# A change to a kernel

A Trainium2 kernel in raw Bass. Each change is traced through the code before it is run; then its result is given, and at the end why.

## The inputs

From the reference program:

~~~python
D_MODEL = 1024
BATCH = 1
SEQ = 512
DEPTH = 2
DEC_BATCH = 8
DEC_SEQ = 8
PAST_LEN = 4096
PAGE_SIZE = 128
HEAD_DIM = 64
H_A = 8
H_B = 8
H_C = D_MODEL // HEAD_DIM
D_A = H_A * HEAD_DIM
D_B = H_B * HEAD_DIM
D_C = H_C * HEAD_DIM
LORA_W = 64
LORA_A = 64
LORA_G = 128
RW_SPLITS = (D_A, 2 * D_A, 3 * D_A, 3 * D_A + LORA_W, 3 * D_A + LORA_W + LORA_A)
RW_COLS = 3 * D_A + LORA_W + LORA_A + LORA_G
FOX_COLS = 3 * D_B + H_B
EVEN_COLS = RW_COLS + FOX_COLS
ODD_COLS = 3 * D_C
D_FF = 4 * D_MODEL
DIL_PAIRS = ((128, 1), (512, 4), (2048, 16))
MAX_WINDOW = max(w for w, _ in DIL_PAIRS)
Q_BLOCK = 128
ROPE_THETA = 10000.0
NORM_EPS = 1e-6
LNX_EPS = 64e-5
ATTN_SCALE = HEAD_DIM ** -0.5
N_EVEN = (DEPTH + 1) // 2
N_ODD = DEPTH // 2
f32 = jnp.float32
kernel_name = "rwkv7_fox_dilated_hybrid_step"
~~~

The reference program's inputs, by name, type and shape:

~~~text
x_prompt: float32 [1, 512, 1024]
x_sample: float32 [8, 8, 1024]
cache_fox_k: float32 [1, 320, 128, 8, 64]
cache_fox_v: float32 [1, 320, 128, 8, 64]
cache_fox_logf: float32 [1, 320, 128, 8]
state_rwkv_wkv: float32 [1, 8, 8, 64, 64]
state_rwkv_shift: float32 [1, 8, 1792]
state_dil_k: float32 [1, 8, 2048, 16, 64]
state_dil_v: float32 [1, 8, 2048, 16, 64]
page_table: int32 [8, 32]
c_prompt: float32 [1, 1024]
c_sample: float32 [8, 1024]
ada_w: float32 [2, 2, 1024, 3072]
ada_b: float32 [2, 2, 3072]
norm_pre: float32 [2, 2, 1024]
norm_post: float32 [2, 2, 1024]
mlp_up: float32 [2, 1024, 4096]
mlp_down: float32 [2, 4096, 1024]
ev_w_in: float32 [1, 1024, 3336]
ev_w_out: float32 [1, 1024, 1024]
rw_mu: float32 [1, 1792]
rw_w0: float32 [1, 512]
rw_w2: float32 [1, 64, 512]
rw_a0: float32 [1, 512]
rw_a2: float32 [1, 64, 512]
rw_g2: float32 [1, 128, 512]
rw_k_k: float32 [1, 512]
rw_k_a: float32 [1, 512]
rw_r_k: float32 [1, 8, 64]
rw_lnx_w: float32 [1, 512]
rw_lnx_b: float32 [1, 512]
fox_b_f: float32 [1, 8]
od_w_in: float32 [1, 1024, 3072]
od_w_out: float32 [1, 1024, 1024]
~~~

## The kernel

This version passes the check below. Parts that the changes do not touch are left out, as marked.

~~~python
from contextlib import ExitStack
import numpy as np
import concourse.bass as bass
from concourse import mybir
P = 128
D = 1024
KC = D // P
NPR = 512
NSEQ, NNEW = 8, 8
NDEC = NSEQ * NNEW
TOK = NPR + NDEC
HALF = TOK // 2
NTILE = NPR // P
HD = 64
DA = 512
RWC, FXC, ODC = 14, 12, 24
RW_COLS = RWC * P
PAGES, PAGE = 32, 128
FF = 4096
DILT = 10
WIN = 2048
SCALE = HD ** -0.5
NEG = -1e30
NW = 4
# ... lines 25 to 30 stand in the diff
AX = mybir.AxisListType
RMAX = bass.bass_isa.ReduceOp.max
RADD = bass.bass_isa.ReduceOp.add
ds = bass.ds
def shape_constants():
    i = np.arange(P)
    a, b = i[:, None], i[None, :]
    one = lambda m: m.astype(np.float32)
    common = {
        "ident": one(a == b),
        "ones": np.ones((P, P), np.float32),
        "blockones": one(a // HD == b // HD),
# ... lines 43 to 53 left out
    seq, t = r // NNEW, r % NNEW
    later8 = np.zeros((P, NDEC))
    later8[:NDEC] = (seq[:, None] == seq[None, :]) & (t[:, None] > t[None, :])
    common["later8"] = later8
    own = np.zeros((P, NSEQ))
    own[:NDEC] = seq[:, None] == np.arange(NSEQ)[None, :]
    common["own"] = own
    mask_new = np.zeros((P, NDEC))
    mask_new[:NDEC] = np.where((seq[:, None] == seq[None, :]) & (t[:, None] <= t[None, :]), 0, NEG)
# ... lines 63 to 95 left out
    keys = dilated_keys()
# ... lines 97 to 114 left out
    def __init__(self, eng, sem, start=0):
        self.eng, self.sem, self.base, self.n = eng, sem, start, 0
# ... lines 117 to 124 left out
def build_trunk(nc, I, O):
# ... lines 126 to 128 left out
    def sem(name):
        count[0] += 1
        live.append(nc.alloc_semaphore(name=f"{name}_{count[0]}"))
        return live[-1]
# ... lines 133 to 145 left out
    def sb(scope, name, shape, dt=F32):
        count[0] += 1
        return scope.enter_context(nc.sbuf_tensor(f"{name}_{count[0]}", shape, dt))
    bank = [top.enter_context(nc.psum_tensor(f"bank{i}", [P, 512], F32)) for i in range(8)]
# ... lines 150 to 154 left out
    yT = sb(top, "yT", [P, KC, TOK])
    wring = [sb(top, f"wring{i}", [P, KC, P]) for i in range(NW)]
    cst = sb(top, "cst", [P, width(at_c)])
    C = {k: cst[:, o:o + n] for k, (o, n) in at_c.items()}
# ... lines 159 to 169 left out
    ident = C["ident"]
# ... lines 171 to 173 left out
    def wait_apart(eng, s, value):
        eng.wait_ge(s, value)
        eng.sem_inc(passed, 1)
    w_loaded = [sem(f"w_loaded{i}") for i in range(NW)]
    w_free = sem("w_free")
    def cols_of(w, first=0):
# ... lines 180 to 213 left out
    def load_and_turn():
        with ExitStack() as sc:
# ... lines 216 to 222 left out
            turned, vec_out, x_out, sig_ok, silu_ok, sct_ok = (sem(n) for n in ("turned", "vec_out", "x_out", "sig_ok", "silu_ok", "sct_ok"))
# ... lines 224 to 322 left out
    def rms_of(src):
        sq_even, sq_odd, sum_ok, std_ok, rstd_ok = (sem(n) for n in ("sq_even", "sq_odd", "sum_ok", "std_ok", "rstd_ok"))
# ... lines 325 to 334 left out
                    last = nc.tensor.matmul(bank[h][:, 0:HALF], C["ones"], hT[:, k, h * HALF:(h + 1) * HALF], start=(k == 0), stop=(k == KC - 1))
# ... lines 336 to 373 left out
    def add_to_stream(sub):
        on_act, on_pe, on_dve, rstd_ok = rms_of(yT)
        dstep, pstep, normed = sem("res_dve"), sem("res_pool"), sem("normed")
        G = 24 * sub + 16
        own = {"dve": (0, 1, 2, 3, 4), "pool": (5, 6, 7)}
# ... lines 379 to 477 left out
    def turn_rows(jobs, extra=None):
        turned, a_out, d_out = sem("row_turned"), sem("row_a"), sem("row_d")
        groups = []
        for src, c0, n, rows in jobs:
# ... lines 482 to 484 left out
        with nc.Block() as block:
# ... lines 486 to 504 left out
            def _(dve):
                for g, (src, c0, q, t, rows) in enumerate(groups):
                    if g % 2 == 1:
                        m = P if t < NTILE else NDEC
                        dve.wait_ge(turned, g + 1)
# ... lines 510 to 514 left out
    def store(eng, dst, src):
        n_stored[0] += 1
        eng.dma_start(dst, src).then_inc(stored, 16)
    def all_stored(eng):
        eng.wait_ge(stored, 16 * n_stored[0])
    def store_rows(rows, prompt_out, sample_out, wait=True):
# ... lines 521 to 525 left out
    def attend_prompt(npairs, qT, kT, vrows, chunk0, bias_mms):
        with ExitStack() as sc:
# ... lines 528 to 533 left out
            copied, score_ok, max_ok, exp_ok, inv_ok, norm_ok, pt_ok, ptc_ok, o_ok, oc_ok = (
                sem(n) for n in ("copied", "score_ok", "max_ok", "exp_ok", "inv_ok", "norm_ok", "pt_ok", "ptc_ok", "o_ok", "oc_ok"))
# ... lines 536 to 538 left out
            with nc.Block() as block:
                @block.gpsimd
                def _(pool):
                    pool.sem_inc(oc_ok, 0) if False else None
                @block.tensor
                def _(pe):
                    with pe.Fori(0, loops) as i:
                        def scores(u):
                            s, hp, qt = units[u]
# ... lines 548 to 550 left out
                            if u >= 4:
                                pe.wait_ge(exp_ok, i * NU + (u - 3))
# ... lines 553 to 555 left out
                            bias_mms(pe, b, i * 4 + 2 * s + hp, qt, n).then_inc(score_ok, 1)
                        def turn(u):
                            s, hp, qt = units[u]
                            pe.wait_ge(norm_ok, i * NU + u + 1)
                            if u >= 2:
                                pe.wait_ge(ptc_ok, i * NU + (u - 1))
                            for kt in range(qt + 1):
                                last = nc.tensor.transpose(bank[4 + u % 2][:, kt * P:(kt + 1) * P], prob[u % 3][:, kt * P:(kt + 1) * P], ident)
                            last.then_inc(pt_ok, 1)
                        def values(u):
                            s, hp, qt = units[u]
                            pe.wait_ge(ptc_ok, i * NU + u + 1)
                            if u >= 2:
                                pe.wait_ge(oc_ok, i * NU + (u - 1))
                            for kt in range(qt + 1):
                                last = nc.tensor.matmul(bank[6 + u % 2][64 * hp:64 * hp + 64, 0:P], VP[s][:, kt, 64 * hp:64 * hp + 64],
                                                        probT[u % 2][:, kt * P:(kt + 1) * P], start=(kt == 0), stop=(kt == qt))
                            last.then_inc(o_ok, 1)
# ... lines 574 to 585 left out
                def _(dve):
                    with dve.Fori(0, loops) as i:
                        for s in range(2):
                            pr = i * 2 + s
                            for dst, src in ((QP[s], qT), (KP[s], kT)):
                                nc.vector.tensor_scalar(dst[:, :], src[:, ds(pr, 1), 0:NPR].rearrange("p a n -> p (a n)"),
                                                        SCALE if dst is QP[s] else 1.0, None, ALU.mult).then_inc(copied, 1)
                            nc.vector.tensor_copy(VP[s][:, :, :], vrows[:, 0:NTILE, ds(pr * P, P)]).then_inc(copied, 1)
                        def maximum(u):
                            s, hp, qt = units[u]
                            dve.wait_ge(score_ok, i * NU + u + 1)
                            nc.vector.tensor_reduce(nmx[:, u % 4:u % 4 + 1], bank[u % 4][:, 0:P * (qt + 1)], AX.X, ALU.max, negate=True).then_inc(max_ok, 1)
                        def normalise(u):
                            s, hp, qt = units[u]
                            dve.wait_ge(exp_ok, i * NU + u + 1)
                            nc.vector.reciprocal(rinv[:, u % 4:u % 4 + 1], rsum[:, u % 4:u % 4 + 1]).then_inc(inv_ok, 1)
                            dve.wait_ge(inv_ok, i * NU + u + 1)
                            nc.vector.tensor_scalar(prob[u % 3][:, 0:P * (qt + 1)], prob[u % 3][:, 0:P * (qt + 1)], rinv[:, u % 4:u % 4 + 1], None,
                                                    ALU.mult).then_inc(norm_ok, 1)
                        def out(u):
                            s, hp, qt = units[u]
                            dve.wait_ge(o_ok, i * NU + u + 1)
                            dst = yT[64 * hp:64 * hp + 64, ds(i * 2 + (chunk0 + s), 1), qt * P:(qt + 1) * P].rearrange("p a n -> p (a n)")
                            nc.vector.tensor_copy(dst, bank[6 + u % 2][64 * hp:64 * hp + 64, 0:P]).then_inc(oc_ok, 1)
# ... lines 610 to 620 left out
                def _(act):
                    with act.Fori(0, loops) as i:
                        def exponent(u):
                            s, hp, qt = units[u]
                            act.wait_ge(max_ok, i * NU + u + 1)
                            if u >= 3:
                                act.wait_ge(pt_ok, i * NU + (u - 2))
                            nc.scalar.activation(prob[u % 3][:, 0:P * (qt + 1)], bank[u % 4][:, 0:P * (qt + 1)], ACT.Exp,
                                                 bias=nmx[:, u % 4:u % 4 + 1], accum_out=rsum[:, u % 4:u % 4 + 1]).then_inc(exp_ok, 1)
                        def copy_turned(u):
                            s, hp, qt = units[u]
                            act.wait_ge(pt_ok, i * NU + u + 1)
                            if u >= 2:
                                act.wait_ge(o_ok, i * NU + (u - 1))
                            nc.scalar.copy(probT[u % 2][:, 0:P * (qt + 1)], bank[4 + u % 2][:, 0:P * (qt + 1)]).then_inc(ptc_ok, 1)
                        exponent(0)
                        exponent(1)
                        for u in range(NU):
# ... lines 639 to 659 stand in the diff
                        body(g)
                else:
                    for g in range(first, NG):
                        body(g)
            def pipeline(eng, step):
                step(0, 0)
                with eng.Fori(0, nv // 2 - 1) as i:
                    step(i * 2 + 1, 1)
                    step(i * 2 + 2, 0)
                step(nv - 1, 1)
# ... lines 670 to 745 stand in the diff
                        scores(vs, par)
                        if type(vs) is int and vs == 0:
                            return
# ... lines 749 to 765 stand in the diff
                            act.wait_ge(sub_ok, vs)
                            st = ST[1 - par]
                            nc.scalar.activation(st[:, :, :], st[:, :, :], ACT.Exp).then_inc(exp_ok, 1)
                        if keys:
                            body(0, H, G)
                            groups(act, 1, body)
                    pipeline(act, step)
# ... lines 773 to 813 stand in the diff
                                                    ALU.add).then_inc(new_out, 1)
                            dve.wait_ge(sc_out, vs * (2 * NG) + (2 * NG + 2))
# ... lines 816 to 845 stand in the diff
            @block.vector
            def _(dve):
                nc.vector.memset(dst[:, :, :, :], 0.0).then_inc(zero, 1)
                dve.wait_ge(zero, 1)
                for half in range(halves):
                    for j in range(4):
                        for hp in range(2):
                            r = slice(64 * hp, 64 * hp + 64)
                            n[0] += 1
# ... lines 855 to 863 stand in the diff
            nbias = sb(outer, "nbias", [NDEC, NSEQ, 8, 8])
            lfrows = sb(outer, "lfrows", [P, 5, 8])
            with ExitStack() as sc:
                qkvT = sb(sc, "qkvT", [P, FXC, TOK])
                krows = sb(sc, "krows", [P, 5, 512])
                vrows = sb(sc, "vrows", [P, 5, 512])
                lf = sb(sc, "lf", [8, TOK])
                t1, t2 = sb(sc, "lf1", [8, TOK]), sb(sc, "lf2", [8, TOK])
                ncum = sb(sc, "ncum", [8, NPR])
                csel = sb(sc, "csel", [8, 8, NPR])
                f_mm, z_ok, e_ok, f_d = sem("f_mm"), sem("z_ok"), sem("e_ok"), sem("f_d")
                def f_pe(pe):
# ... lines 876 to 880 left out
                def f_dve(dve):
                    st = Steps(dve, f_d)
                    dve.wait_ge(f_mm, 1)
                    for h in range(2):
                        nc.vector.tensor_scalar(lf[:, h * HALF:(h + 1) * HALF], bank[4 + h][0:8, 0:HALF], bf_sb[:, 0:1], None, ALU.add).then_inc(z_ok, 1)
# ... lines 886 to 888 left out
                    st(nc.vector.tensor_tensor(lf[:, :], t1[:, :], t2[:, :], ALU.subtract))
                    st(nc.vector.tensor_tensor_scan(ncum[:, :], C["ones"][0:8, 0:1].to_broadcast([8, NPR]), lf[:, 0:NPR], 0.0, ALU.mult, ALU.add))
                    st(nc.vector.scalar_tensor_tensor(csel[:, :, :], ncum[:, :].unsqueeze(1).to_broadcast([8, 8, NPR]), -1.0,
                                                      C["sel8"][0:8, :].unsqueeze(2).to_broadcast([8, 8, NPR]), ALU.mult, ALU.mult))
# ... lines 893 to 901 left out
                def pe_extra(pe):
# ... lines 903 to 907 left out
                    nc.tensor.matmul(bank[5][0:NDEC, 0:8], C["later8"][0:NDEC, :], lfrows[0:NDEC, 4, :], start=True, stop=True).then_inc(nb_ok, 1)
                def dve_extra(dve):
# ... lines 910 to 913 left out
                    nc.vector.tensor_tensor(nbias[:, :, :, :].rearrange("p b h q -> p b h q"),
                                            bank[5][0:NDEC, 0:8].unsqueeze(1).unsqueeze(3).to_broadcast([NDEC, NSEQ, 8, 8]),
                                            C["mask_new"][0:NDEC, :].rearrange("p (b q) -> p b q", b=NSEQ).unsqueeze(2).to_broadcast([NDEC, NSEQ, 8, 8]),
                                            ALU.add).then_inc(new_c, 1)
                    nc.vector.tensor_copy(KNEW[:, :, :], qkvT[:, 4:8, NPR:TOK]).then_inc(new_c, 1)
                    nc.vector.tensor_copy(VNEW[:, :], vrows[0:NDEC, 4, :]).then_inc(new_c, 1) if False else None
# ... lines 920 to 925 left out
                with nc.Block() as block:
                    @block.vector
                    def _(dve):
                        nc.vector.tensor_copy(VNEW[:, :], vrows[0:NDEC, 4, :]).then_inc(vn, 1)
                        dve.wait_ge(vn, 1)
                def bias_mms(pe, b, head, qt, n):
                    nc.tensor.matmul(b[:, 0:n], C["ones"][0:8, :], csel[:, ds(head, 1), 0:n].rearrange("p a n -> p (a n)"), start=False, stop=False)
# ... lines 933 to 938 left out
            with ExitStack() as sc:
# ... lines 940 to 943 left out
                own_ok, t_ok, t_out, r_ok, r_out = (sem(n) for n in ("own_ok", "t_ok", "t_out", "r_ok", "r_out"))
                src = I["cache_fox_logf"][0].rearrange("n p h -> n (p h)")
                with nc.Block() as block:
                    @block.sync
                    def _(sp):
                        with sp.Fori(0, NSEQ // 2) as i:
                            for s in range(2):
                                wait_apart(sp, t_ok, i * 2 + (s + 1))
                                for p in range(PAGES):
                                    page = sp.value_load(pt_sb[0:1, ds(i * (2 * PAGES) + s * PAGES + p, 1)], min_val=0, max_val=319)
                                    sp.dma_start(lfp[s][p:p + 1, :], src[ds(page, 1), :]).then_inc(lf_in[s], 16)
                    @block.tensor
                    def _(pe):
                        pe.sem_inc(t_ok, 2)
                        pe.wait_ge(own_ok, 1)
# ... lines 959 to 971 left out
                                nc.tensor.matmul(o, C["ones"], lft[s][:, :, PAGES:2 * PAGES], start=False, stop=False)
                                nc.tensor.matmul(o, C["ones"][0:NDEC, :],
                                                 lown[:, ds(b, 1), :].rearrange("p a h -> p (a h)").unsqueeze(2).to_broadcast([NDEC, 8, PAGES]),
                                                 start=False, stop=True).then_inc(r_ok, 1)
                    @block.vector
                    def _(dve):
                        dve.sem_inc(t_out, 2)
                        dve.sem_inc(r_out, 2)
                        nc.vector.tensor_tensor(lown[:, :, :], lfrows[0:NDEC, 4, :].unsqueeze(1).to_broadcast([NDEC, NSEQ, 8]),
                                                C["own"][0:NDEC, :].unsqueeze(2).to_broadcast([NDEC, NSEQ, 8]), ALU.mult).then_inc(own_ok, 1)
                        with dve.Fori(0, NSEQ // 2) as i:
                            for s in range(2):
# ... lines 984 to 987 left out
                                nc.vector.tensor_copy(decay[:, ds(b, 1), :, :].rearrange("p a h g -> p (a h g)"), bank[2 + s][:, 0:256]).then_inc(r_out, 1)
            def load_page(cache):
                src = I[cache][0].rearrange("n p h d -> n p (h d)")
                def load(sp, vs, par, tile, slot, dst, done):
                    page = sp.value_load(pt_sb[0:1, ds(vs * PAGES + tile, 1)], min_val=0, max_val=319)
                    sp.dma_start(dst[:, :], src[ds(page, 1), :, :].rearrange("a p n -> p (a n)")).then_inc(done, 16)
                return load
            def bias_of(vs, t0, n):
# ... lines 996 to 999 left out
    def rwkv():
        with ExitStack() as sc:
# ... lines 1002 to 1064 left out
            with nc.Block() as block:
# ... lines 1066 to 1085 left out
                def _(pe):
                    pe.wait_ge(th, 2)
                    for j, (kind, c) in enumerate(jobs):
# ... lines 1089 to 1091 left out
                        src = (tw, p[64:128, 12, :], tg)[kind]
# ... lines 1093 to 1108 left out
            halves = [(c, h, slice(h * HALF, (h + 1) * HALF)) for c in range(4) for h in range(2)]
# ... lines 1110 to 1167 left out
            X = pfl[:, 1024:2048].rearrange("p (h t) -> p h t", h=8)
# ... lines 1169 to 1254 left out
            def prompt_chunks(t):
                rr, ro, uu, uo, ss, so, yy, yo = (sem(n) for n in ("rr", "ro", "uu", "uo", "ss", "so", "yy", "yo"))
                s1_ = sem("s1_")
                with nc.Block() as block:
                    @block.tensor
                    def _(pe):
                        for q in range(2):
# ... lines 1262 to 1267 left out
                            for pr in range(4):
                                nc.tensor.matmul(bank[4 * q][r, pr * P:(pr + 1) * P], e[:, pr, 0, cols], sbd[:, pr, :], start=True, stop=False,
                                                 skip_group_check=True)
# ... lines 1271 to 1284 left out
                            for h in range(8):
                                pr, hb, hc = h // 2, slice(64 * (h % 2), 64 * (h % 2) + 64), slice(h * 64, h * 64 + 64)
                                if h % 2 == 0:
                                    nc.tensor.matmul(bank[4 * q + 3][:, pr * 64:pr * 64 + 64], sbd[:, pr, :], e[:, pr, 1, cols], start=True, stop=False,
                                                     skip_group_check=True)
# ... lines 1290 to 1325 left out
    def sample_chunks(env):
        p, d, e, bonus, am, XT, row, rsb, nU, sT, pend = (env[k] for k in ("p", "d", "e", "bonus", "am", "XT", "row", "rsb", "nU", "sT", "pend"))
        pfl = flat(p)
        halves = env["halves"]
# ... lines 1330 to 1337 left out
        with nc.Block() as block:
# ... lines 1339 to 1400 left out
            def _(dve):
# ... lines 1402 to 1411 left out
                nc.vector.tensor_tensor(e[:, :, 0, cols], bank[5][:, 0:256].rearrange("p (a t) -> p a t", a=4), sxt[:, :, 1, :], ALU.add).then_inc(y_o, 1)
                own = C["own"][0:NDEC, :].unsqueeze(2).to_broadcast([NDEC, NSEQ, 64])
# ... lines 1414 to 1421 left out
                for a in range(4):
                    nc.vector.tensor_tensor(s0T[:, a, :, :], bank[a][:, :].rearrange("p (b v) -> p b v", b=NSEQ), s0T[:, a, :, :], ALU.add).then_inc(st_a, 1)
                dve.wait_ge(st_a, 4)
                for a in range(4):
                    nc.vector.tensor_tensor(s0T[:, a, :, :], s0T[:, a, :, :], pend[:, a, 8:16].unsqueeze(2).to_broadcast([P, NSEQ, 64]), ALU.mult).then_inc(st_o, 1)
# ... lines 1427 to 1435 left out
        with nc.Block() as block:
# ... lines 1437 to 1442 left out
            def _(pe):
                for c in range(4):
                    for h in range(2):
                        last = nc.tensor.matmul(bank[2 * c + h][:, 0:HALF], C["blockones"], y[:, c, h * HALF:(h + 1) * HALF], start=True, stop=True)
                last.then_inc(m_ok, 1)
                pe.wait_ge(sq, 9)
                for c in range(4):
                    for h in range(2):
                        last = nc.tensor.matmul(bank[2 * c + h][:, 0:HALF], C["blockones"], z[:, c, h * HALF:(h + 1) * HALF], start=True, stop=True)
                last.then_inc(v_ok, 1)
            @block.scalar
            def _(act):
                act.wait_ge(v_ok, 1)
                for c, h, cs_ in halves:
                    nc.scalar.activation(z[:, c, cs_], bank[2 * c + h][:, 0:HALF], ACT.Sqrt, bias=eps_lnx, scale=1.0 / HD).then_inc(sd_ok, 1)
            @block.vector
            def _(dve):
                dve.wait_ge(m_ok, 1)
                for c, h, cs_ in halves:
                    nc.vector.scalar_tensor_tensor(y[:, c, cs_], bank[2 * c + h][:, 0:HALF], -1.0 / HD, y[:, c, cs_], ALU.mult, ALU.add).then_inc(sq, 1)
                dve.wait_ge(sq, 8)
                nc.vector.tensor_tensor(z, y, y, ALU.mult).then_inc(sq, 1)
                dve.wait_ge(sd_ok, 8)
                st = Steps(dve, fin)
                st(nc.vector.reciprocal(z, z))
                st(nc.vector.tensor_tensor(y, y, z, ALU.mult))
                for c in range(4):
                    st.go(nc.vector.tensor_scalar(y[:, c, :], y[:, c, :], vec[:, V_LW + c:V_LW + c + 1], vec[:, V_LB + c:V_LB + c + 1], ALU.mult, ALU.add))
                st.settle()
                st(nc.vector.tensor_tensor(y, y, bonus[:, :, :], ALU.add))
                st(nc.vector.tensor_tensor(yT[:, 0:4, :], yT[:, 0:4, :], y, ALU.mult))
    def dilated():
# ... lines 1475 to 1481 stand in the diff
            with nc.Block() as block:
                @block.sync
                def _(sp):
                    sp.dma_start(oc_[:, :], I["cst_odd"]).then_inc(oc_in, 16)
                    sp.wait_ge(oc_in, 16)
            with ExitStack() as sc:
                qkvT = sb(sc, "qkvTd", [P, ODC, TOK])
                project(ODIN, hT, *plain_copies(qkvT))
                sw_ok, sin_ok, cos_ok, rot = (sem(n) for n in ("sw_ok", "sin_ok", "cos_ok", "rot"))
                with nc.Block() as block:
                    @block.tensor
                    def _(pe):
# ... lines 1494 to 1505 left out
                    def _(dve):
                        for c in range(16):
# ... lines 1508 to 1511 left out
                            for h in range(2):
                                cs_ = slice(h * HALF, (h + 1) * HALF)
# ... lines 1514 to 1516 left out
                            nc.vector.tensor_tensor(qkvT[:, c, :], qkvT[:, c, :], t, ALU.add).then_inc(rot, 1)
# ... lines 1518 to 1529 left out
                with nc.Block() as block:
                    @block.vector
                    def _(dve):
                        nc.vector.tensor_copy(KNEW[:, :, :], qkvT[:, 8:16, NPR:TOK]).then_inc(nw, 1)
                        nc.vector.tensor_copy(VNEW[:, :], vrows[0:NDEC, 4, :]).then_inc(nw, 1)
# ... lines 1535 to 1542 left out
            def load_tile(name):
                src = I[name][0].rearrange("b w h d -> b w (h d)")
                early = src.rearrange("b (g r) n -> b g r n", r=16)
                def load(sp, vs, par, tile, slot, dst, done):
                    b = (vs - par) // 2 if type(vs) is int else None
                    seq = b if b is not None else seq_of(vs, par)
# ... lines 1549 to 1553 left out
                    sp.dma_start(dst[:, :], a).then_inc(done, 16)
# ... lines 1555 to 1569 left out
    with top:
# ... lines 1571 to 1576 left out
        with nc.Block() as block:
            @block.vector
            def _(dve):
                nc.vector.tensor_copy(yT[:, :, :], hT[:, :, :]).then_inc(swap_back, 1)
# ... lines 1581 to 1588 left out
        with nc.Block() as block:
            @block.vector
            def _(dve):
                nc.vector.tensor_copy(yT[:, :, :], hT[:, :, :]).then_inc(swap_back, 1)
# ... lines 1593 to 1626 left out
~~~

## The check

Each version is built for the chip and then run in the instruction-level simulator with its race detector on. The run must end, and the outputs must be finite and agree with the reference within bounds. A version can fail by a data race, a semaphore race, a deadlock, NaN or inf, wrong values, a read of memory that it has not written, or a refusal by the build. The simulator fills memory that was never written with NaN and refuses most reads of bytes that still belong to an earlier tile.

## Change 1, to the kernel above

~~~diff
--- before.py
+++ after.py
@@ -25,6 +25,7 @@
 BODY = 8
 INV_SQRT_E = float(np.exp(np.float64(-0.5)))
 F32 = mybir.dt.float32
+F16 = mybir.dt.float16
 I32 = mybir.dt.int32
 ALU = mybir.AluOpType
 ACT = mybir.ActivationFunctionType
@@ -639,21 +640,31 @@
                             if u + 2 < NU:
                                 exponent(u + 2)
                             copy_turned(u)
-    def attend_past(nv, nt, G, chunk0, QB, KNEW, VNEW, load_k, load_v, bias_of, new_bias_of, halves):
+    def attend_past(nv, nt, G, chunk0, Q, KNEW, VNEW, load_k, load_v, bias_of, new_bias_of, halves):
+        QB, QH, QL = Q
         NG = nt // G
         H = G // 2
+        NB = 4
+        LAG = 2
+        turned = [bank[i] for i in (0, 1, 6, 7)]
+        assert G % NB == 0 or (NG == 1 and 2 * nt % NB == 0)
+        buf = lambda par, k: (par * nt + k) % NB
         with ExitStack() as sc:
             K = [sb(sc, f"kslot{i}", [P, 512]) for i in range(G)]
             V = [sb(sc, f"vslot{i}", [P, 512]) for i in range(G)]
-            KT = [sb(sc, f"KT{i}", [P, 512]) for i in range(2)]
+            KH = [sb(sc, f"KH{i}", [P, 512], F16) for i in range(NB)]
+            KL = [sb(sc, f"KL{i}", [P, 512], F16) for i in range(NB)]
             ST = [sb(sc, f"ST{i}", [P, nt + 1, 64]) for i in range(2)]
-            cmx, amx, csum, asum, ainv = (sb(sc, n, [P, 2, 64]) for n in ("cmx", "amx", "csum", "asum", "ainv"))
+            cmx, amx, csum = (sb(sc, n, [P, 2, 64]) for n in ("cmx", "amx", "csum"))
+            ainv = sb(sc, "ainv", [64, 1])
+            OM = sb(sc, "OM", [64, 8, 64])
+            OD = sb(sc, "OD", [64, nv, 64])
             k_in = [sem(f"k_in{i}") for i in range(G)]
             v_in = [sem(f"v_in{i}") for i in range(G)]
-            kt_ok, kt_out, sc_ok, sc_out, new_ok, new_out, v_used, o_ok, o_out = (
-                sem(n) for n in ("kt_ok", "kt_out", "sc_ok", "sc_out", "new_ok", "new_out", "v_used", "o_ok", "o_out"))
-            cmx_ok, amx_ok, sub_ok, exp_ok, csum_ok, asum_ok, inv_ok, clear = (
-                sem(n) for n in ("cmx_ok", "amx_ok", "sub_ok", "exp_ok", "csum_ok", "asum_ok", "inv_ok", "clear"))
+            kt_ok, hi_out, lo_out, sc_ok, sc_out, new_ok, new_out, v_used, o_ok, o_out = (
+                sem(n) for n in ("kt_ok", "hi_out", "lo_out", "sc_ok", "sc_out", "new_ok", "new_out", "v_used", "o_ok", "o_out"))
+            cmx_ok, amx_ok, sub_ok, exp_ok, csum_ok, inv_ok, own_ok, clear, back_ok, back_out = (
+                sem(n) for n in ("cmx_ok", "amx_ok", "sub_ok", "exp_ok", "csum_ok", "inv_ok", "own_ok", "clear", "back_ok", "back_out"))
             def groups(eng, first, body):
                 if NG - first > 1:
                     with eng.Fori(first, NG) as g:
@@ -670,76 +681,67 @@
             with nc.Block() as block:
                 @block.sync
                 def _(sp):
-                    def keys(vs, par):
+                    def step(vs, par):
                         def body(g):
                             for k in range(G):
                                 wait_apart(sp, kt_ok, vs * nt + (g * G + k + 1))
                                 load_k(sp, vs, par, g * G + k, k, K[k], k_in[k])
                         groups(sp, 0, body)
-                    def values(vs, par):
-                        def body(g):
-                            for k in range(G):
-                                wait_apart(sp, v_used, vs * nt + (g * G + k + 1))
-                                load_v(sp, vs, par, g * G + k, k, V[k], v_in[k])
-                        groups(sp, 0, body)
-                    def step(vs, par):
-                        keys(vs, par)
-                        if type(vs) is int and vs == 0:
-                            return
-                        values(vs - 1, 1 - par)
                     pipeline(sp, step)
-                    values(nv - 1, 1)
                 @block.tensor
                 def _(pe):
                     pe.sem_inc(kt_ok, G)
                     pe.sem_inc(v_used, G)
                     pe.sem_inc(o_ok, 1)
                     def scores(vs, par):
-                        def body(g):
-                            def turn(k):
-                                pe.wait_ge(k_in[k], (vs * NG + g + 1) * 16)
-                                pe.wait_ge(kt_out, vs * nt + (g * G + k + 1))
-                                for j in range(4):
-                                    last = nc.tensor.transpose(bank[k % 2][:, j * P:(j + 1) * P], K[k][:, j * P:(j + 1) * P], ident)
-                                last.then_inc(kt_ok, 1)
-                            def products(k):
-                                pe.wait_ge(kt_out, vs * nt + (g * G + k + 3))
-                                if k % H == 0:
-                                    pe.wait_ge(sc_out, vs * (2 * NG) + (g * 2 + k // H + 1))
-                                for j in range(4):
-                                    last = nc.tensor.matmul(bank[2 + k // H][:, (k % H) * 64 + 16 * j:(k % H) * 64 + 16 * j + 16],
-                                                            KT[k % 2][:, j * P:(j + 1) * P],
-                                                            QB[:, ds(vs, 1), j, :].rearrange("p a n -> p (a n)"),
-                                                            start=True, stop=True)
-                                last.then_inc(sc_ok, 1)
-                            turn(0)
-                            for k in range(1, G):
-                                turn(k)
-                                products(k - 1)
-                            products(G - 1)
-                        groups(pe, 0, body)
+                        q = lambda t, j: t[:, ds(vs, 1), j, :].rearrange("p a n -> p (a n)")
+                        def turn(g, k):
+                            b = turned[buf(par, k)]
+                            pe.wait_ge(k_in[k], (vs * NG + g + 1) * 16)
+                            pe.wait_ge(lo_out, vs * nt + (g * G + k + 1))
+                            for j in range(4):
+                                last = nc.tensor.transpose(b[:, j * P:(j + 1) * P], K[k][:, j * P:(j + 1) * P], ident)
+                            last.then_inc(kt_ok, 1)
+                        def products(g, k):
+                            i = buf(par, k)
+                            wait_apart(pe, lo_out, vs * nt + (g * G + k + NB + 1))
+                            if k % H == 0:
+                                wait_apart(pe, sc_out, vs * (2 * NG) + (g * 2 + k // H + 1))
+                            for j in range(4):
+                                o = bank[2 + k // H][:, (k % H) * 64 + 16 * j:(k % H) * 64 + 16 * j + 16]
+                                jc = slice(j * P, (j + 1) * P)
+                                nc.tensor.matmul(o, KH[i][:, jc], q(QH, j), start=True, stop=False)
+                                nc.tensor.matmul(o, KH[i][:, jc], q(QL, j), start=False, stop=False)
+                                last = nc.tensor.matmul(o, KL[i][:, jc], q(QH, j), start=False, stop=True)
+                            last.then_inc(sc_ok, 1)
+                        def body(g, first=False):
+                            for k in range(G):
+                                turn(g, k)
+                                if k >= LAG:
+                                    products(g, k - LAG)
+                                elif not first:
+                                    products(g - 1, k - LAG + G)
+                        body(0, True)
+                        groups(pe, 1, body)
+                        for k in range(G - LAG, G):
+                            products(NG - 1, k)
                         wait_apart(pe, new_out, vs + 1)
                         for j in range(4):
                             c = j + 4 * (par if halves == 2 else 0)
-                            last = nc.tensor.matmul(bank[4][0:NDEC, 16 * j:16 * j + 16], KNEW[:, c, :],
-                                                    QB[:, ds(vs, 1), j, :].rearrange("p a n -> p (a n)"), start=True, stop=True)
+                            last = nc.tensor.matmul(bank[4][0:NDEC, 16 * j:16 * j + 16], KNEW[:, c, :], q(QB, j), start=True, stop=True)
                         last.then_inc(new_ok, 1)
                     def values(vs, par):
+                        st = ST[par]
                         pe.wait_ge(exp_ok, vs + 1)
                         pe.wait_ge(o_out, vs + 1)
-                        for j in range(4):
-                            c = j + 4 * (par if halves == 2 else 0)
-                            nc.tensor.matmul(bank[5 + par][:, 16 * j:16 * j + 16], VNEW[:, c * P:(c + 1) * P],
-                                             ST[par][0:NDEC, nt, 16 * j:16 * j + 16], start=(j == 0), stop=False, skip_group_check=True)
-                        def body(g):
-                            for k in range(G):
-                                pe.wait_ge(v_in[k], (vs * NG + g + 1) * 16)
-                                for j in range(4):
-                                    last = nc.tensor.matmul(bank[5 + par][:, 16 * j:16 * j + 16], V[k][:, j * P:(j + 1) * P],
-                                                            ST[par][:, ds(g * G + k, 1), 16 * j:16 * j + 16].rearrange("p a n -> p (a n)"),
-                                                            start=False, stop=True, skip_group_check=True)
-                                last.then_inc(v_used, 1)
-                        groups(pe, 0, body)
+                        half = 512 * (par if halves == 2 else 0)
+                        nc.tensor.matmul(bank[5][0:64, :], st[0:NDEC, nt, :], VNEW[:, half:half + 512], start=True, stop=False)
+                        for n in range(nt):
+                            g, k = n // G, n % G
+                            pe.wait_ge(v_in[k], vs * (16 * NG) + 16 * (g + 1))
+                            nc.tensor.matmul(bank[5][0:64, :], st[:, n, :], V[k][:, :], start=False, stop=(n == nt - 1)).then_inc(v_used, 1)
+                        pe.wait_ge(csum_ok, vs + 1)
+                        nc.tensor.matmul(bank[4][0:64, 64:65], csum[:, par, :], C["ones"][:, 0:1], start=True, stop=True)
                         pe.wait_ge(v_used, vs * nt + (nt + G))
                         pe.sem_inc(o_ok, 1)
                     def step(vs, par):
@@ -749,17 +751,21 @@
                         values(vs - 1, 1 - par)
                     pipeline(pe, step)
                     values(nv - 1, 1)
+                    pe.wait_ge(o_out, nv + 1)
+                    for vs in range(nv):
+                        last = nc.tensor.transpose(bank[vs // 8][0:64, (vs % 8) * 64:(vs % 8) * 64 + 64], OD[:, vs, :], ident[0:64, 0:64])
+                    last.then_inc(back_ok, 1)
                 @block.scalar
                 def _(act):
-                    act.sem_inc(kt_out, 2)
                     def step(vs, par, keys=True):
                         first = type(vs) is int and vs == 0
                         def body(g, lo=0, hi=G):
                             for k in range(lo, hi):
+                                i = buf(par, k)
                                 act.wait_ge(kt_ok, vs * nt + (g * G + k + 1 + G))
-                                if not (first and type(g) is int and g == 0 and k < 2):
-                                    act.wait_ge(sc_ok, vs * nt + (g * G + k - 1))
-                                nc.scalar.copy(KT[k % 2][:, :], bank[k % 2][:, :]).then_inc(kt_out, 1)
+                                if not (first and type(g) is int and g == 0 and k < NB):
+                                    act.wait_ge(sc_ok, vs * nt + (g * G + k + 1 - NB))
+                                nc.scalar.copy(KH[i][:, :], turned[i][:, :]).then_inc(hi_out, 1)
                         if keys:
                             body(0, 0, H)
                         if not first:
@@ -773,41 +779,56 @@
                     step(nv, 0, keys=False)
                 @block.gpsimd
                 def _(pool):
+                    def values(vs, par):
+                        def body(g):
+                            for k in range(G):
+                                wait_apart(pool, v_used, vs * nt + (g * G + k + 1))
+                                load_v(pool, vs, par, g * G + k, k, V[k], v_in[k])
+                        groups(pool, 0, body)
                     def step(vs, par):
+                        if not (type(vs) is int and vs == 0):
+                            values(vs - 1, 1 - par)
                         wait_apart(pool, cmx_ok, vs + 1)
                         nc.gpsimd.partition_all_reduce(amx[:, par, :], cmx[:, par, :], P, RMAX).then_inc(amx_ok, 1)
-                        wait_apart(pool, csum_ok, vs + 1)
-                        nc.gpsimd.partition_all_reduce(asum[:, par, :], csum[:, par, :], P, RADD).then_inc(asum_ok, 1)
                     pipeline(pool, step)
+                    values(nv - 1, 1)
                 @block.vector
                 def _(dve):
+                    dve.sem_inc(lo_out, NB)
                     dve.sem_inc(sc_out, 2)
                     dve.sem_inc(new_out, 1)
-                    dve.sem_inc(o_out, 2)
+                    dve.sem_inc(o_out, 1)
                     def step(vs, par, keys=True):
                         first = type(vs) is int and vs == 0
+                        st, q = ST[1 - par], 1 - par
+                        def low(g, k):
+                            i = buf(par, k)
+                            dve.wait_ge(hi_out, vs * nt + (g * G + k + 1))
+                            nc.vector.tensor_tensor(KL[i][:, :], turned[i][:, :], KH[i][:, :], ALU.subtract).then_inc(lo_out, 1)
                         def half(g, hf):
                             dve.wait_ge(sc_ok, vs * nt + (g * G + (hf + 1) * H))
                             t0 = g * G + hf * H
                             out = ST[par][:, ds(t0, H), :].rearrange("p t (h q) -> p t h q", h=8)
                             nc.vector.tensor_tensor(out, bank[2 + hf][:, 0:64 * H].rearrange("p (t h q) -> p t h q", t=H, h=8),
                                                     bias_of(vs, t0, H), ALU.add).then_inc(sc_out, 1)
-                        def body(g):
-                            half(g, 0)
-                            half(g, 1)
+                        def body(g, start=False):
+                            for k in range(G):
+                                low(g, k)
+                                if k == LAG and not start:
+                                    half(g - 1, 1)
+                                if k == H + LAG:
+                                    half(g, 0)
+                                if start and k == LAG and not first:
+                                    dve.wait_ge(amx_ok, vs)
+                                    nc.vector.tensor_tensor(st[:, :, :], st[:, :, :], amx[:, q, :].unsqueeze(1).to_broadcast([P, nt + 1, 64]),
+                                                            ALU.subtract).then_inc(sub_ok, 1)
                         if keys:
                             if not first:
                                 dve.wait_ge(o_ok, vs)
-                            half(0, 0)
                             nc.vector.memset(ST[par][NDEC:P, nt, :], NEG).then_inc(clear, 1)
-                        if not first:
-                            st, q = ST[1 - par], 1 - par
-                            dve.wait_ge(amx_ok, vs)
-                            nc.vector.tensor_tensor(st[:, :, :], st[:, :, :], amx[:, q, :].unsqueeze(1).to_broadcast([P, nt + 1, 64]),
-                                                    ALU.subtract).then_inc(sub_ok, 1)
-                        if keys:
-                            half(0, 1)
+                            body(0, True)
                             groups(dve, 1, body)
+                            half(NG - 1, 1)
                             dve.wait_ge(new_ok, vs + 1)
                             nc.vector.tensor_tensor(ST[par][0:NDEC, nt, :].rearrange("p (h q) -> p h q", h=8),
                                                     bank[4][0:NDEC, 0:64].rearrange("p (h q) -> p h q", h=8), new_bias_of(vs, par),
@@ -816,30 +837,35 @@
                             dve.wait_ge(new_out, vs + 2)
                             dve.wait_ge(clear, vs + 1)
                             nc.vector.tensor_reduce(cmx[:, par, :], ST[par][:, :, :].rearrange("p t c -> p c t"), AX.X, ALU.max).then_inc(cmx_ok, 1)
+                        else:
+                            dve.wait_ge(amx_ok, vs)
+                            nc.vector.tensor_tensor(st[:, :, :], st[:, :, :], amx[:, q, :].unsqueeze(1).to_broadcast([P, nt + 1, 64]),
+                                                    ALU.subtract).then_inc(sub_ok, 1)
                         if not first:
                             dve.wait_ge(exp_ok, vs)
                             nc.vector.tensor_reduce(csum[:, q, :], st[:, :, :].rearrange("p t c -> p c t"), AX.X, ALU.add).then_inc(csum_ok, 1)
-                            dve.wait_ge(asum_ok, vs)
-                            nc.vector.reciprocal(ainv[:, q, :], asum[:, q, :]).then_inc(inv_ok, 1)
+                            dve.wait_ge(o_ok, vs + 1)
+                            nc.vector.reciprocal(ainv[:, :], bank[4][0:64, 64:65]).then_inc(inv_ok, 1)
                             dve.wait_ge(inv_ok, vs)
-                            dve.wait_ge(o_ok, vs + 1)
-                            if halves == 2:
-                                seq = (vs - 1 - q) // 2 if type(vs) is int else None
-                            for hp in range(2):
-                                r = slice(64 * hp, 64 * hp + 64)
-                                if halves == 2:
-                                    c = chunk0 + 4 * q
-                                    col = (vs - 1 - q) * 4 + NPR
-                                else:
-                                    c = chunk0
-                                    col = (vs - 1) * 8 + NPR
-                                last = nc.vector.tensor_tensor(yT[r, c:c + 4, ds(col, 8)],
-                                                               bank[5 + q][r, 0:64].rearrange("p (j a q) -> p j a q", j=4, a=2)[:, :, hp, :],
-                                                               ainv[r, q, :].rearrange("p (j a q) -> p j a q", j=4, a=2)[:, :, hp, :], ALU.mult)
-                            last.then_inc(o_out, 1)
+                            nc.vector.scalar_tensor_tensor(OM[:, :, :], bank[5][0:64, :].rearrange("p (h d) -> p h d", h=8), ainv[:, 0:1],
+                                                           C["own"][0:64, :].unsqueeze(2).to_broadcast([64, 8, 64]), ALU.mult, ALU.mult).then_inc(own_ok, 1)
+                            dve.wait_ge(own_ok, vs)
+                            nc.vector.tensor_reduce(OD[:, ds(vs - 1, 1), :].rearrange("p a d -> p (a d)"), OM[:, :, :].rearrange("p h d -> p d h"),
+                                                    AX.X, ALU.add).then_inc(o_out, 1)
                     pipeline(dve, step)
                     step(nv, 0, keys=False)
-    def build_queries(dst, src, nch, halves):
+                    dve.wait_ge(back_ok, 1)
+                    for vb in range(nv // 8):
+                        nb = 8 // halves
+                        for half_ in range(halves):
+                            for hp in range(2):
+                                c, col = chunk0 + 4 * half_, NPR + vb * nb * 8
+                                src = bank[vb][0:64, :].rearrange("d (b e j a q) -> d e a b j q", b=nb, e=halves, j=4, a=2)[:, half_, hp]
+                                dst = yT[64 * hp:64 * hp + 64, c:c + 4, col:col + nb * 8].rearrange("d j (b q) -> d b j q", b=nb)
+                                nc.vector.tensor_copy(dst, src).then_inc(back_out, 1)
+                    dve.wait_ge(back_out, (nv // 8) * halves * 2)
+    def build_queries(Q, src, nch, halves):
+        dst, high, rest = Q
         zero, qb_ok = sem("zero"), sem("qb_ok")
         n = [0]
         with nc.Block() as block:
@@ -855,9 +881,13 @@
                             nc.vector.tensor_scalar(dst[r, half::halves, j, 8 * hp:8 * hp + 8], dec(src[r, 4 * half + j, NPR:TOK]), SCALE, None,
                                                     ALU.mult).then_inc(qb_ok, 1)
                 dve.wait_ge(qb_ok, n[0])
+                nc.vector.tensor_copy(high[:, :, :, :], dst[:, :, :, :]).then_inc(qb_ok, 1)
+                dve.wait_ge(qb_ok, n[0] + 1)
+                nc.vector.tensor_tensor(rest[:, :, :, :], dst[:, :, :, :], high[:, :, :, :], ALU.subtract).then_inc(qb_ok, 1)
+                dve.wait_ge(qb_ok, n[0] + 2)
     def fox():
         with ExitStack() as outer:
-            QB = sb(outer, "QB", [P, NSEQ, 4, 16])
+            QB = [sb(outer, n, [P, NSEQ, 4, 16], dt) for n, dt in (("QB", F32), ("QH", F16), ("QL", F16))]
             KNEW = sb(outer, "KNEW", [P, 4, NDEC])
             VNEW = sb(outer, "VNEW", [NDEC, 512])
             decay = sb(outer, "decay", [P, NSEQ, 8, PAGES])
@@ -1475,7 +1505,7 @@
         with ExitStack() as outer:
             oc_ = sb(outer, "oc_", [P, width(at_od)])
             R = {k: oc_[:, o:o + n] for k, (o, n) in at_od.items()}
-            QB = sb(outer, "QBd", [P, 2 * NSEQ, 4, 16])
+            QB = [sb(outer, n, [P, 2 * NSEQ, 4, 16], dt) for n, dt in (("QBd", F32), ("QHd", F16), ("QLd", F16))]
             KNEW = sb(outer, "KNEWd", [P, 8, NDEC])
             VNEW = sb(outer, "VNEWd", [NDEC, D])
             oc_in = sem("oc_in")
~~~

### Trace

1. Hunks in order.
- Adds `F16`.
- `attend_past`: `QB` becomes the triple `Q`. `KT` becomes `KH`/`KL` (4 fp16 slots each). The transposes use banks 0, 1, 6, 7. `asum` goes; `ainv` is `[64, 1]`; `OM` and `OD` are new. Semaphores `hi_out`, `lo_out`, `own_ok`, `back_ok`, `back_out` are new, and `kt_out`, `asum_ok` go.
- Sync: value loads leave this queue.
- Tensor: turns run 2 ahead of products, with three fp16 matmuls per product. Values go to `bank[5][0:64, :]`, and a new column sum goes to `bank[4][0:64, 64:65]`. Final transposes go to banks 0 and 1.
- Scalar: copies to `KH`.
- Pool: issues the value loads; the second all-reduce goes.
- Vector: `low`, moved `half` and subtraction, a new normalisation through `OM`/`OD`, copies into `yT`.
- `build_queries`, `fox`, `dilated`: high and rest tensors in fp16.

2. Slot numbering. `buf = (par * nt + k) % NB`. In the paged case nt = PAGES = 32, so the slot is k % 4, and the assert makes G a multiple of 4 when NG > 1. In the dilated case nt = DILT = 10: odd vs start at slot 2, which is where ten tiles of the even vs leave off. Consecutive tiles therefore rotate through four slots without a skip.

3. Can a turn overwrite a transposed bank still being read? Call the global tile number n. The turn waits for `lo_out >= n + 1`, and `dve.sem_inc(lo_out, NB)` gives 4 at the start. Tiles 0 to 3 pass at once; tile 4 needs 5, which is `low(0)` complete; tile 9 needs 10, which is six lows, 0 to 5, and slot 1 was last used by tile 5. `low` itself waits for `hi_out >= n + 1`, so the scalar copy of that bank is behind it. The bank is free on both readers.

4. Can `KH` or `KL` be overwritten under a product? The scalar copy of tile n waits for `sc_ok >= n - 3`, that is product n-4 complete. It is skipped only for the first four tiles of all. `KL` has no such wait of its own, but `low(n)` waits for `hi_out >= n + 1`, which follows the scalar wait. Products wait for `lo_out >= n + 5`, i.e. n+1 lows, and every low follows its own high copy, so both operands exist.

5. Do score banks and groups hold? Each 16-column group runs start=True, False, stop=True back to back. A later start clears bits in bank 2 or 3, but earlier groups there are closed, so nothing is added later. Reuse of bank 2 at k = 0 waits for `sc_out >= 2g + 1`: at g = 1 this is 3, one half read above the initial 2, namely half(0, 0). Bank 3 at k = H needs 4, which is half(0, 1).

6. Could the new interleaving lock up? In group 0, `half(g, 0)` sits after `low(H + 2)` and needs H products. Product H-1 is issued after turn H+1, which needs only earlier lows. In group 1, `half(g - 1, 1)` comes after low 2; product G-1 of the previous group is issued after turn 1 of this group. Both are already reachable. The scalar engine waits for `sub_ok` after H copies, H being at least 4 or 5, while the subtraction needs, of the lows, only those through low 2, besides its wait for `amx_ok` from the pool. No cycle there.

7. Pool queue: values(vs-1) are loaded before `cmx_ok` of vs is served. PE values(vs-1) needs `exp_ok`, whose maximum came from pool step vs-1, and `csum_ok` from the vector engine, which sums after `cmx_ok` without waiting for the maximum of vs. Loads can finish, then the reduce proceeds. A V slot waits for `v_used >= n + 1` with G preloaded, so its previous reader is complete.

8. New values accumulation in bank 5: lhsT `st[0:NDEC, nt, :]` with `VNEW` has K = 64, M = 64, N = 512, one full bank. Then 32 or 10 accumulating matmuls follow with K = 128. Each carries `.then_inc(v_used, 1)`. Reuse waits for `o_out >= vs + 1`, initial 1, so the reduction for vs-1 has ended; its input `OM` came from a completed read of bank 5 through `own_ok`.

9. The column sum in bank 4. The lines are, in order: `pe.wait_ge(csum_ok, vs + 1)`; `nc.tensor.matmul(bank[4][0:64, 64:65], csum[:, par, :], C["ones"][:, 0:1], start=True, stop=True)`; `pe.wait_ge(v_used, vs * nt + (nt + G))`; `pe.sem_inc(o_ok, 1)`. Does anything signal that this matmul has landed? It has no `then_inc`. Trip vs = 0, nt = 10, G = 10: `v_used` reaches 20 on the tenth value matmul, issued before the column-sum matmul. That wait can therefore be met while the column-sum matmul is still in flight. The middle trip vs = 5 (target 70) and the last, vs = 15 (target 170), have the same shape.

10. Might `sem_inc` itself wait for the matmul? The Trainium skill's page on PSUM states that a sequencer-only instruction follows earlier ones only to dispatch, so an increment on it can fire while a matmul is in flight; completion is signalled by an increment attached to the matmul. `pe.sem_inc(o_ok, 1)` is a standalone increment, and the code's own wait on `v_used` before it treats it that way.

11. Does the reader have another wait? Vector: `dve.wait_ge(o_ok, vs + 1)` then `nc.vector.reciprocal(ainv[:, :], bank[4][0:64, 64:65])`. In its step vs = 1 it needs `o_ok` 2: initial 1 plus the increment of values(0). Nothing else in between is incremented by PE after the column-sum matmul. `csum_ok` orders the matmul's input, not its output. So the PE write and the vector read of bank 4 are unordered, in the same bank and quadrants, in every vs.

12. Other uses of bank 4: the next new-key matmul follows products that need lows of the next step, which come after `dve.wait_ge(inv_ok, vs)`; that read is safe. The new-key scores were read before `csum_ok`, since vector waits for `new_out` before the maximum. Those two close.

13. Remaining places. Final transposes wait for `o_out >= nv + 1`, so all `OD` rows exist, and `back_ok` is attached to the last transpose, which completes in program order. `high` and `rest` are separated by `qb_ok` waits. fp16 outputs go to SBUF only, and the matmuls pair fp16 with fp16. SBUF grows by some 8 to 13 KiB per partition; the total cannot be formed because other allocations are left out.

14. Weighing. The slot rotation and the fp16 splitting hold. The unsignalled column-sum matmul is met on the first pass of normalisation and exists on every schedule, since no wait covers it. The expected result is a race report on bank 4 between the PE write and the vector reciprocal; stale values would be only a consequence of it.

Verdict before the run: it fails with a data race (chance of passing: 8 in 100).

### Result

The version failed with a data race.

~~~text
PsumBankConflict: PSUM bank conflict (core 0): DVE READ(bank4) and the earlier PE WRITE(bank4) both use PSUM bank 4, partitions 0-31, and nothing orders them: the earlier instruction is PE instruction #2498 and engine DVE is only synchronized with PE instructions through #2497.
Prior Instruction I-5892 :  PE Matmult wait:S[csum_ok_183]>=R[PE_tmp_5313] out=[dt.float32@bank4_set+64:[[512, 64], [1, 1]]] in=[dt.float32@cst_8_set+128:[[852, 128], [1, 1]], dt.float32@csum_149_set:[[128, 128], [1, 64]]] start_tensor_calc=True stop_tensor_calc=True tile_size=(128, 64) tile_position=(0, 0) 
Current Instruction I-8608 : DVE Reciprocal wait:S[o_ok_177]>=R[DVE_tmp_8585] out=[dt.float32@ainv_150_set:[[1, 64], [1, 1]]] in=[dt.float32@bank4_set+64:[[512, 64], [1, 1]]]  update:S[inv_ok_184]++1
~~~

## Trying a fix

Steps 9 to 11 already found this fault. PE Matmult I-5892, instruction #2498, is the column sum gated by `csum_ok_183`. DVE Reciprocal I-8608 reads `bank4` after waiting only on `o_ok_177`, which covers PE through #2497. The `o_ok` increment belongs on that matmul.

~~~diff
--- before.py
+++ after.py
@@ -742,7 +742,6 @@
                             nc.tensor.matmul(bank[5][0:64, :], st[:, n, :], V[k][:, :], start=False, stop=(n == nt - 1)).then_inc(v_used, 1)
                         pe.wait_ge(csum_ok, vs + 1)
-                        nc.tensor.matmul(bank[4][0:64, 64:65], csum[:, par, :], C["ones"][:, 0:1], start=True, stop=True)
                         pe.wait_ge(v_used, vs * nt + (nt + G))
-                        pe.sem_inc(o_ok, 1)
+                        nc.tensor.matmul(bank[4][0:64, 64:65], csum[:, par, :], C["ones"][:, 0:1], start=True, stop=True).then_inc(o_ok, 1)
                     def step(vs, par):
                         scores(vs, par)
~~~

The increment of `o_ok` now follows completion of the column-sum matmul, and the retained `v_used` wait still covers every value matmul before it. The count stays one per `vs` above the initial 1, and the moved wait needs only matmuls already issued, so no cycle is added. No space is added. The remaining risk is a second fault behind this early report, such as an untested ordering later in the loop or the fp16 bounds. Chance of passing: 84 in 100.

The patched version passed the check.

The run confirms the cure in the check; it was not run on a chip. The whole change stays. Because the `v_used` wait now precedes the column sum, that matmul can no longer overlap the last value matmuls. The printed code shows no other such place.

## Why change 1 failed

The deciding rule comes from the Trainium skill's page on PSUM: a sequencer increment follows earlier engine instructions only to dispatch, while one attached to the matmul fires at completion. Before the change only value matmuls preceded the increment of `o_ok`, the `v_used` wait covered them, and the sum came from the pool through `asum_ok`.

On a chip. A PE write against a vector read of one bank and quadrant at the same time raises `PSUM_COLLISION`, mostly with wrong reads.

The trace in hindsight. The trace's forecast was right, and for the right cause. Steps 9 to 11 decided it, and they hold. Recounted: targets 20, 70 and 170 in step 9, 2 in step 11, 10 with six lows in step 3, 3 and 4 in step 5, and roughly 9 and 13 KiB of growth in step 13. Step 9's G = 10 and step 6's H of at least 4 or 5 rest on calls that are left out; the finding does not depend on them. The failing run settles step 10's doubt for the checker, and the patched version's pass shows no second fault that this check can see.

To carry over. When a change puts a new matmul between the last signalled matmul and a standalone `sem_inc` that releases a reader, check that the reader's release follows the new matmul's completion: for example, that matmul or a later one carries the increment, the engine or the reader waits on a count from one of them, or the increment sits on a drain. A wait on an earlier matmul's count does not cover a later one.
